# A change to a kernel

A Trainium2 kernel in raw Bass. Each change is traced through the code before it is run; then its result is given, and at the end why.

## The inputs

From the reference program:

~~~python
D_MODEL = 1024
BATCH = 1
SEQ = 256
DEPTH = 1
GDN_HEADS = 8
GDN_DK = 128
GDN_DV = 128
GDN_CONV = 4
GDN_CHUNK = 64
NSA_HEADS = 8
NSA_GROUPS = 2
NSA_DH = 128
CMP_BLOCK = 32
CMP_STRIDE = 16
CMP_HIDDEN = 256
SEL_BLOCK = 64
SEL_TOPN = 16
WINDOW = 512
NSA_Q_BLOCK = 32
FORCE_BONUS = 1000.0
REL_BUCKETS = 32
REL_MAX_DIST = 1024
FFN_HIDDEN = ((8 * D_MODEL + 3 * 256 - 1) // (3 * 256)) * 256
NORM_EPS = 1e-6
GDN_QK_W = GDN_HEADS * GDN_DK
GDN_V_W = GDN_HEADS * GDN_DV
NSA_W = NSA_HEADS * NSA_DH
NSA_KV_W = NSA_GROUPS * NSA_DH
IN_SPLITS = (GDN_QK_W, GDN_QK_W, GDN_V_W, GDN_V_W, GDN_HEADS, GDN_HEADS,
             NSA_W, 6 * NSA_KV_W, 3 * NSA_HEADS, 2 * D_MODEL)
IN_WIDTH = sum(IN_SPLITS)
kernel_name = "hybrid_gdn_nsa_gated_merge_swiglu"
_drawn_inputs = setup_inputs
def setup_inputs(seed: int = 0) -> dict:
    key = jax.random.key(seed)
    ks = jax.random.split(key, 21)
    L = DEPTH
    f32 = jnp.float32
    def nrm(k, shape, scale):
        return jax.random.normal(k, shape, f32) * scale
    dt = jnp.exp(jax.random.uniform(ks[5], (L, GDN_HEADS), f32, math.log(1e-3), math.log(1e-1)))
    return {
        "x": nrm(ks[0], (BATCH, SEQ, D_MODEL), 1.0),
        "norm1_w": 1.0 + nrm(ks[1], (L, D_MODEL), 0.02),
        "w_in": nrm(ks[2], (L, D_MODEL, IN_WIDTH), D_MODEL ** -0.5),
        "conv_w": nrm(ks[3], (L, GDN_CONV, 2 * GDN_QK_W + GDN_V_W), GDN_CONV ** -0.5),
        "a_log": jnp.log(jax.random.uniform(ks[4], (L, GDN_HEADS), f32, 1.0, 16.0)),
        "dt_bias": dt + jnp.log(-jnp.expm1(-dt)),
        "gdn_norm_w": 1.0 + nrm(ks[6], (L, GDN_DV), 0.02),
        "cmp_pe": nrm(ks[7], (L, 2, CMP_BLOCK, NSA_DH), 0.02),
        "cmp_w1": nrm(ks[8], (L, 2, CMP_BLOCK * NSA_DH, CMP_HIDDEN), (CMP_BLOCK * NSA_DH) ** -0.5),
        "cmp_w2": nrm(ks[9], (L, 2, CMP_HIDDEN, NSA_DH), CMP_HIDDEN ** -0.5),
        "q_norm_w": 1.0 + nrm(ks[10], (L, NSA_DH), 0.02),
        "k_norm_w": 1.0 + nrm(ks[11], (L, 3, NSA_DH), 0.02),
        "rel_bias": nrm(ks[12], (REL_BUCKETS, NSA_HEADS), 0.5),
        "w_proj_a": nrm(ks[13], (L, GDN_V_W, D_MODEL), GDN_V_W ** -0.5),
        "w_proj_b": nrm(ks[14], (L, NSA_W, D_MODEL), NSA_W ** -0.5),
        "w_out": nrm(ks[15], (L, D_MODEL, D_MODEL), D_MODEL ** -0.5),
        "norm2_w": 1.0 + nrm(ks[16], (L, D_MODEL), 0.02),
        "w_gate": nrm(ks[17], (L, D_MODEL, FFN_HIDDEN), D_MODEL ** -0.5),
        "w_up": nrm(ks[18], (L, D_MODEL, FFN_HIDDEN), D_MODEL ** -0.5),
        "w_down": nrm(ks[19], (L, FFN_HIDDEN, D_MODEL), FFN_HIDDEN ** -0.5),
    }
def setup_inputs(seed=0):
    import zlib
    import numpy as np
    out = dict(_drawn_inputs(seed))
    spreads = {}
    factors = {'norm1_w': 4.28,
     'gdn_norm_w': 8.0,
     'cmp_pe': 43.521,
     'q_norm_w': 8.0,
     'k_norm_w': 8.0,
     'norm2_w': 13.517,
     'rel_bias': 4.98}
    for name, (base, spread) in spreads.items():
        noise = np.random.default_rng([zlib.crc32(name.encode()), seed]).standard_normal(out[name].shape)
        drawn = base * np.exp(spread * noise) if base else spread * noise
        out[name] = jnp.asarray(drawn.astype(out[name].dtype))
    for name, factor in factors.items():
        out[name] = (out[name] * factor).astype(out[name].dtype)
    return out
~~~

## The kernel

This version passes the check below. Parts that the changes do not touch are left out, as marked.

~~~python
import math
from contextlib import ExitStack
import concourse.bass as bass
import numpy as np
from concourse import mybir
D_MODEL, SEQ = 1024, 256
HEADS, DH = 8, 128
GROUPS = 2
CMP_BLOCK, CMP_STRIDE, CMP_HIDDEN = 32, 16, 256
NCMP = SEQ // CMP_STRIDE - CMP_BLOCK // CMP_STRIDE + 1
CONV = 4
REL_BUCKETS, REL_MAX_DIST = 32, 1024
FFN = ((8 * D_MODEL + 3 * 256 - 1) // (3 * 256)) * 256
EPS = 1e-6
P = 128
TT = SEQ // P
KT = D_MODEL // P
CW = 256
# ... lines 19 to 28 left out
ROW_N1, ROW_N2, ROW_GDN, ROW_QN, ROW_KN, ROW_PE = 0, KT, 2 * KT, 2 * KT + 1, 2 * KT + 2, 2 * KT + 5
# ... lines 30 to 47 left out
AT = {k: n for n, k in enumerate(CHUNKS)}
# ... lines 49 to 65 left out
AHEAD = (AT["nq", 0], AT["nq", 2])
# ... lines 67 to 97 left out
UNITS = [(h, t) for h in range(HEADS) for t in range(TT)]
# ... lines 99 to 112 left out
LATE_IN_SLOT = (AT["wv", 0], AT["wv", 1], AT["gz", 0])
# ... lines 114 to 117 left out
def slot_splits(n):
    if n - 1 in TAIL:
        return []
    if n in EARLY_SPLIT:
        return [EARLY_SPLIT[n]]
    return [] if n + 1 in EARLY_SPLIT.values() else [n + 1]
# ... lines 124 to 133 left out
OUT_PIECES = [(0, slice(0, 512)), (0, slice(512, 1024)), (1, slice(0, 512)), (1, slice(512, 768)), (1, slice(768, 1024))]
# ... lines 135 to 140 left out
def hybrid_block(nc, x, norm1_w, w_in, conv_w, a_log, dt_bias, gdn_norm_w, cmp_pe, cmp_w1, cmp_w2,
# ... lines 142 to 146 left out
    with ctx:
        KB = 1024
# ... lines 149 to 179 left out
        x_sb = ar(0, "x_sb", (P, TT, D_MODEL))
        xn_sb = ar(1, "xn_sb", (P, TT, D_MODEL))
# ... lines 182 to 194 left out
        gu = [ar(2, f"gu{i}", (P, SEQ), off=(2 + i) * KB) for i in range(2)]
# ... lines 196 to 213 left out
        sc = [at(f"sc{i}", sc_at + i * 2 * KB, [P, 2, SEQ]) for i in range(2)]
# ... lines 215 to 244 left out
        col = {n: col_all[:, j] for j, n in enumerate(col_names)}
# ... lines 246 to 253 left out
        scol = {n: own("s_" + n, [P, 8]) for n in ("c", "d", "x", "nm", "se", "fac")}
        xs = own("xs", [P, TT, 3])
        kcT = own("kcT", [P, GROUPS, 32])
        ps = [ctx.enter_context(nc.psum_tensor(f"ps{i}", [P, 512], f32)) for i in range(8)]
# ... lines 258 to 261 left out
        def sem(name):
            return ctx.enter_context(nc.semaphore(name))
# ... lines 264 to 268 left out
        root_in, rstd_ready = sem("root_in"), sem("rstd_ready")
        roots = sem("roots")
        raw_early = [sem(f"raw_early{i}") for i in range(2)]
        rows_cum, sel_done, et_masked = sem("rows_cum"), sem("sel_done"), sem("et_masked")
# ... lines 273 to 279 stand in the diff
        csum_mm, csum_out, csum_tr = sem("csum_mm"), sem("csum_out"), sem("csum_tr")
        xres_in, out_done = sem("xres_in"), sem("out_done")
# ... lines 282 to 288 stand in the diff
        g_mm = sem("g_mm")
        g_out = [sem(f"g_out{i}") for i in range(GRING)]
# ... lines 291 to 301 left out
        nq_sq, nq_turned, nq_out = sem("nq_sq"), sem("nq_turned"), sem("nq_out")
        key_copied, key_in, key_n = sem("key_copied"), sem("key_in"), sem("key_n")
# ... lines 304 to 311 stand in the diff
        gside, uside = sem("gside"), sem("uside")
        mix_turned = sem("mix_turned")
        x1_rstd, rows_mm, rows_out, dn_last = sem("x1_rstd"), sem("rows_mm"), sem("rows_out"), sem("dn_last")
        x1_done, gsum_done, usum_done, sg_done, gu_done, g_hi_done, g_lo_done, fin = (sem(n) for n in (
            "x1_done", "gsum_done", "usum_done", "sg_done", "gu_done", "g_hi_done", "g_lo_done", "fin"))
# ... lines 317 to 322 left out
        def wait_bank(eng, n, t=0):
            kind, i = CHUNKS[n]
            if kind == "gu":
# ... lines 326 to 363 left out
        def tap(k, a, j):
            tile_no = {0: 8, 1: 0, 2: 16}[k // 4] + 2 * (k % 4) + a
# ... lines 366 to 373 left out
        def level_tiles(l):
            s = P // 2
            if l < LEVELS - 1:
                return [(slice(s * d, s * d + s),) * 2 for d in range(P // s)]
            return [(slice(0, P // 2), slice(P // 2, P))]
# ... lines 379 to 385 left out
        def pcol(name, b):
            return col[name][:, 2 * b:2 * b + 2, :].rearrange("p h t -> p (h t)")
        def wide_col(name, b):
            return pcol(name, b).unsqueeze(2).to_broadcast([P, 4, P])
# ... lines 390 to 397 stand in the diff
                    sp.dma_start(raw[n][:, k, :], chunk_source(n)[0][1][:, k, :]).then_inc(landed, 16)
            def load_chunk(n):
                m = RAW_BEFORE[n]
                if m is None and n in AHEAD:
                    sp.wait_ge(csum_mm, 2)
                if m is not None:
                    if m in SPLIT_NO:
                        sp.wait_ge(hi_done, SPLIT_NO[m] + 1)
                        wait_lo(sp, SPLIT_NO[m])
                    else:
                        sp.wait_ge(half_done, 2 * m + 2)
                for where, src in chunk_source(n):
                    r = raw[RAW_OF[n]]
                    dst = r[:, :, where] if where is not None else r[:].rearrange("p k c -> p (k c)").rearrange("p (k c) -> p k c", k=src.shape[1])
# ... lines 412 to 418 stand in the diff
            load_chunk(3)
            wi = w_in[0].rearrange("(k p) n -> p k n", p=P)
            sp.dma_start(wsm[:, :, 0:2 * HEADS], wi[:, :, GA:GA + 2 * HEADS]).then_inc(small_in, 16)
            sp.dma_start(wsm[:, :, 2 * HEADS:], wi[:, :, NGATE:NGATE + 3 * HEADS]).then_inc(small_in, 16)
            for n in range(4, len(CHUNKS)):
                load_chunk(n)
                if n == AT["gv", 2]:
                    sp.wait_ge(rows_cum, 1)
                    sp.dma_start(bass.AP(sub_a.tensor, 0, [[P, HEADS * TT], [1, P]]), gc_rows[:]).then_inc(rows_stored, 16)
                if n == AT["gv", 3]:
                    sp.wait_ge(rows_stored, 16)
                    sp.dma_start(ET[:], bass.AP(sub_a.tensor, 0, [[0, P], [P, HEADS * TT], [1, P]])).then_inc(rows_in, 16)
            for i, (t, c) in enumerate(OUT_PIECES):
                sp.wait_ge(fin, i + 1)
                sp.dma_start(out[0].rearrange("(t p) d -> p t d", p=P)[:, t, c], out_sb[:, t, c]).then_inc(out_done, 16)
            sp.wait_ge(out_done, 16 * len(OUT_PIECES))
        @block.gpsimd
        def _(pool):
# ... lines 437 to 442 left out
            pool.dma_start(rows_b[ROW_N2:ROW_N2 + KT, :], norm2_w[0].rearrange("(k p) -> k p", p=P)).then_inc(vec_in, 16)
# ... lines 444 to 519 left out
        def _(act):
            count = [0]
            def link(ins):
                count[0] += 1
                ins.then_inc(act_step, 1)
                act.wait_ge(act_step, count[0])
# ... lines 526 to 542 left out
                    act.wait_ge(half_done, 2 * SPLIT[s - NSPL] + 2)
                nc.scalar.activation(w_hi[s % NSPL][:], raw[RAW_OF[n]][:], ACT.Copy).then_inc(hi_done, 1)
            act.wait_ge(ones_set, 1)
# ... lines 546 to 555 stand in the diff
            nc.scalar.activation(cols_b[:, ROW_N1:ROW_N1 + KT], ps[7][:, P + ROW_N1:P + ROW_N1 + KT], ACT.Copy).then_inc(n1_cols, 1)
            act.wait_ge(raw_first, 16)
            nc.scalar.activation(w_hi[0][:, 0:2, :], raw[0][:, 0:2, :], ACT.Copy).then_inc(first_hi, 1)
            act.wait_ge(raw_second, 16)
            nc.scalar.activation(w_hi[0][:, 2:KT // 2, :], raw[0][:, 2:KT // 2, :], ACT.Copy).then_inc(first_hi, 1)
            for k in range(KT):
# ... lines 562 to 565 left out
                if k == 0:
                    act.wait_ge(n1_cols, 1)
                nc.scalar.activation(h_hi[:, k, :], ps[2 + k // 2][:, (k % 2) * SEQ:(k % 2 + 1) * SEQ], ACT.Copy,
                                     scale=cols_b[:, ROW_N1 + k:ROW_N1 + k + 1]).then_inc(h_hi_done, 1)
# ... lines 570 to 580 left out
            def small_logs():
                nc.scalar.activation(col["t0"][:], col["t0"][:], ACT.Ln, bias=ones[:, 0:1]).then_inc(pre_act, 1)
            def decay_factors():
# ... lines 584 to 587 left out
                nc.scalar.activation(gates[:], small[:, :, 2 * HEADS:], ACT.Tanh, scale=0.5).then_inc(pre_act, 1)
            def decays():
                for b in range(NB):
                    act.wait_ge(rows_diff, b + 1)
                    nc.scalar.activation(problems(ET, b), problems(ET, b), ACT.Exp, scale=-1.0).then_inc(et_ready, 1)
# ... lines 593 to 633 left out
            def evacuate_wide(n, t):
                kind, i = CHUNKS[n]
                j = i - 1 + t
                if kind == "nq":
# ... lines 638 to 643 left out
                    for q in range(4):
                        h = 2 * (i - 1) + q
                        nc.scalar.activation(sc[0][:, q // 2, q % 2 * P:(q % 2 + 1) * P], bank[:, q * P:(q + 1) * P], ACT.Square,
                                             accum_out=col["rn"][:, h, t:t + 1]).then_inc(nq_sq, 1)
# ... lines 648 to 710 left out
            def gdn(name, blocks):
                for b in blocks:
# ... lines 713 to 719 left out
                    elif name == "w0":
# ... lines 721 to 724 left out
                        nc.scalar.activation(problems(Db, b)[:, 1:4:2, :], b4[:, 2:4, :], ACT.Copy, scale=-1.0).then_inc(done, 1)
                    elif name == "v1":
# ... lines 727 to 730 left out
                        for hh in range(2):
                            h = 2 * b + hh
                            ins = nc.scalar.activation(problems(Db, b)[:, 2 * hh + 1, :], b4[:, 2 + hh, :], ACT.Copy,
                                                       scale=col["gl"][:, h, 1:2])
# ... lines 735 to 738 left out
                    elif name == "o1":
                        act.wait_ge(done, u // GRING + 1)
                        nc.scalar.activation(problems(kn, b), problems(kT, b), ACT.Square).then_inc(ss_ready, 1)
            def misc(m):
                if m in (TURN_KS, TURN_KW):
# ... lines 744 to 746 left out
                    nc.scalar.activation(dst, log_ps[:].rearrange("p (t g c) -> p t g c", t=TT, g=GROUPS), ACT.Copy,
                                         scale=wk[:, 1 + j:2 + j]).then_inc(m_out, 1)
                elif m == TURN_KC:
                    act.wait_ge(m_pe, m + 1)
                    act.wait_ge(ones_set, 3)
                    nc.scalar.activation(kcT[:, :, 0:NCMP], log_ps[:, 0:32].rearrange("p (g c) -> p g c", g=GROUPS)[:, :, 0:NCMP],
                                         ACT.Copy, scale=wk[:, 0:1]).then_inc(m_out, 1)
# ... lines 754 to 767 left out
                elif m == LOGITS_C:
                    act.wait_ge(m_pe, m + 1)
                    act.wait_ge(key_n, 1)
                    nc.scalar.activation(sc[0][:].rearrange("p a c -> p (a c)"), log_ps[:], ACT.Copy).then_inc(m_out, 1)
                elif m == TURN_PC:
                    act.wait_ge(m_pe, m + 1)
                    nc.scalar.activation(pcT[:], log_ps[:].rearrange("p (a c) -> p a c", a=2 * TT), ACT.Copy).then_inc(m_out, 1)
            def hidden(c):
# ... lines 776 to 789 stand in the diff
                    act.wait_ge(t_mm, j + 1)
                    if j >= 2:
                        act.wait_ge(v_mm, j - 1)
                    nb = 2 * (t + 1)
                    nc.scalar.activation(pt[j % 2][:, 0:nb, :], pt_ps[:].rearrange("p (a c) -> p a c", a=4)[:, 0:nb, :], ACT.Copy).then_inc(t_out, 1)
                if i >= 3:
                    j = i - 3
# ... lines 797 to 802 stand in the diff
                    nc.scalar.activation(h_hi[:, k, :], ps[2 + k // 2][:, (k % 2) * SEQ:(k % 2 + 1) * SEQ], ACT.Copy,
                                         scale=cols_b[:, ROW_N2 + k:ROW_N2 + k + 1]).then_inc(h_hi_done, 1)
            for n in range(len(CHUNKS) + 1):
# ... lines 806 to 808 left out
                else:
                    conv_phase = n <= FIRST_STAGE_SLOT
                    if not conv_phase and n != AT["gu", 1]:
# ... lines 812 to 814 left out
                    if n + 1 < len(CHUNKS) and n not in LATE_IN_SLOT:
                        for m in slot_splits(n):
# ... lines 817 to 842 left out
                for half in range(2):
# ... lines 844 to 864 left out
                    for b in SPLIT_YA.get((n, half), []):
                        u = stage_use("ot", b)
                        act.wait_ge(g_mm, u + 1)
                        nc.scalar.activation(ya_hi[:, 2 * b:2 * b + 2, :].rearrange("p k c -> p (k c)"), gdn_ps[u % GRING][:], ACT.Copy,
                                             scale=zw[:]).then_inc(ya_hi_done, 1)
# ... lines 870 to 881 left out
        def _(dve):
            count = [0]
            def link(ins):
                count[0] += 1
                ins.then_inc(dve_step, 1)
                dve.wait_ge(dve_step, count[0])
# ... lines 888 to 892 left out
            def split_lo(n):
                if n not in SPLIT_NO:
                    return
                if n == 2:
                    split_lo_halves(n)
                    return
                s = SPLIT_NO[n]
                dve.wait_ge(raw_in[RAW_OF[n]], 16 * loads_before(n))
                dve.wait_ge(hi_done, s + 1)
                nc.vector.tensor_tensor(w_lo[s % NSPL][:], raw[RAW_OF[n]][:], w_hi[s % NSPL][:].bitcast(f32),
                                        ALU.subtract).then_inc(lo_done, 1)
            def rsqrt(y, xx, u, done=None):
# ... lines 905 to 911 left out
                link(nc.vector.scalar_tensor_tensor(u, u, -10.0 / 3.0, u, ALU.add, ALU.mult))
                last = nc.vector.scalar_tensor_tensor(y, u, 5.0, y, ALU.add, ALU.mult)
# ... lines 914 to 917 left out
            def radicand(dst, sums, scale, eps, after=1.0):
                return nc.vector.tensor_scalar(dst, sums, scale * RSQ_C / after ** 2, eps * RSQ_C / after ** 2, ALU.mult, ALU.add)
            def h_low(before, row, tiles=range(KT)):
                for k in tiles:
                    dve.wait_ge(h_hi_done, before + 2 * (k // 2) + 2)
                    nc.vector.scalar_tensor_tensor(h_lo[:, k, :], ps[2 + k // 2][:, (k % 2) * SEQ:(k % 2 + 1) * SEQ],
                                                   cols_b[:, row + k:row + k + 1], h_hi[:, k, :].bitcast(f32),
# ... lines 925 to 937 stand in the diff
                dve.wait_ge(roots, t + 1)
                link(nc.vector.reciprocal(y, root))
                link(nc.vector.scalar_tensor_tensor(part, square, y, y, ALU.mult, ALU.mult))
                link(nc.vector.scalar_tensor_tensor(part, part, -10.0 / 3.0, part, ALU.add, ALU.mult))
                nc.vector.scalar_tensor_tensor(y, part, 5.0, y, ALU.add, ALU.mult).then_inc(rstd_ready, 1)
            def scale_x(t, c):
# ... lines 944 to 954 stand in the diff
            dve.wait_ge(n1_cols, 1)
            for q in range(2):
# ... lines 957 to 959 left out
                h_low(0, ROW_N1, (2 * q, 2 * q + 1))
            h_low(0, ROW_N1, range(KT // 2, KT))
            split_lo_halves(1)
            dve.wait_ge(pre_pe, 3)
            link(nc.vector.tensor_copy(cols_b[:, ROW_N2:], ps[7][:, P + ROW_N2:P + NROWS]))
# ... lines 965 to 970 left out
            def small_columns():
# ... lines 972 to 977 left out
                nc.vector.tensor_tensor(col["t0"][:], col["t1"][:], col["t2"][:], ALU.min).then_inc(cols_ready, 1)
                link(nc.vector.tensor_scalar(col["t1"][:], col["t1"][:], 0.0, None, ALU.max))
            def small_gates():
                dve.wait_ge(pre_act, 2)
                link(nc.vector.tensor_tensor(col["t1"][:], col["t1"][:], col["t0"][:], ALU.add))
                nc.vector.scalar_tensor_tensor(col["g"][:], col["t1"][:], -1.0, par[:, 0, :].unsqueeze(2).to_broadcast([P, HEADS, TT]), ALU.mult, ALU.mult).then_inc(pre_dve, 1)
            def decay_factors():
# ... lines 985 to 987 left out
                nc.vector.tensor_tensor(col["gl"][:].rearrange("p h t -> p (h t)"), ps[7][:, 400:416],
                                        col["gc"][:].rearrange("p h t -> p (h t)"), ALU.subtract).then_inc(cols_ready, 1)
            def stage_columns():
                dve.wait_ge(pre_act, 3)
                link(nc.vector.tensor_scalar(col["beta"][:], col["beta"][:], 0.5, 0.5, ALU.mult, ALU.add))
                nc.vector.tensor_tensor(col["gl"][:, :, 1], col["eg"][:, :, 1], col["rq"][:, :, 1], ALU.mult).then_inc(stage_cols, 1)
                link(nc.vector.tensor_tensor(col["beta"][:], col["beta"][:], col["rk"][:], ALU.mult))
                nc.vector.scalar_tensor_tensor(col["nbeta"][:], col["beta"][:], -1.0, col["rk"][:], ALU.mult, ALU.mult).then_inc(stage_cols, 1)
                nc.vector.scalar_tensor_tensor(col["nk"][:], col["t1"][:], 1.0 / RSQ_C, col["rk"][:], ALU.mult, ALU.mult)
                nc.vector.tensor_tensor(col["kf"][:, :, 0], col["kf"][:, :, 0], col["rk"][:, :, 0], ALU.mult)
                nc.vector.tensor_copy(col["kf"][:, :, 1], col["eg"][:, :, 1]).then_inc(stage_cols, 1)
# ... lines 999 to 1132 left out
            def misc(m):
                if m == W2_K:
                    dve.wait_ge(m_pe, m + 1)
                    link(nc.vector.tensor_copy(kc[:].rearrange("p g d -> p (g d)"), log_ps[0:NCMP, 0:GROUPS * DH]))
                    for g in range(GROUPS):
                        link(nc.vector.tensor_tensor_reduce(sc[1][0:NCMP, 0, 0:DH], kc[:, g, :], kc[:, g, :], 1.0, 0.0, ALU.mult, ALU.add,
                                                            accum_out=scol["d"][0:NCMP, g:g + 1]))
                    link(radicand(scol["d"][0:NCMP, 2:4], scol["d"][0:NCMP, 0:2], 1.0 / DH, EPS))
                    rsqrt(scol["d"][0:NCMP, 4:6], scol["d"][0:NCMP, 2:4], scol["d"][0:NCMP, 6:8])
                    nc.vector.tensor_tensor(kc[:], kc[:], scol["d"][0:NCMP, 4:6].unsqueeze(2).to_broadcast([NCMP, GROUPS, DH]), ALU.mult).then_inc(m_out, 1)
                elif m == TURN_LC:
                    dve.wait_ge(m_pe, m + 1)
                    dve.wait_ge(bias_in, 64)
                    lg = log_ps[:].rearrange("p (b c n) -> p b c n", b=2 * TT, c=4)
# ... lines 1147 to 1153 left out
                        link(nc.vector.tensor_tensor(pc[:, b, :, 0:k], lg[:, b, :, 0:k], of_head(col["rn"], a, t).unsqueeze(2).to_broadcast([P, 4, k]), ALU.mult))
# ... lines 1155 to 1163 left out
            def add_oc(b):
                dve.wait_ge(oc_out, 2)
                dve.wait_ge(v_out, 4 * b + 4)
                o = nqT[:, 2 * b:2 * b + 2, :].rearrange("p h c -> p (h c)")
                nc.vector.tensor_tensor(o, o, oc[:, b, :], ALU.add).then_inc(oc_added, 1)
# ... lines 1169 to 1180 left out
            def unit(i):
                if i < len(UNITS):
                    h, t = UNITS[i]
                    w = P * (t + 1)
                    dve.wait_ge(l_mm, i + 1)
                    if i >= 3:
                        dve.wait_ge(t_mm, i - 2)
# ... lines 1188 to 1194 stand in the diff
                    h, t = UNITS[j]
                    w = P * (t + 1)
                    dve.wait_ge(e_done, 2 * j + 2)
                    c2 = slice(2 * (j % 3), 2 * (j % 3) + 2)
                    link(nc.vector.reciprocal(scol["fac"][:, c2], scol["se"][:, c2]))
                    nc.vector.tensor_tensor(scol["fac"][:, c2], scol["fac"][:, c2], gates[:, t, 3 * h + 1:3 * h + 3], ALU.mult).then_inc(fac_ready, 1)
                    dve.wait_ge(fac_ready, j + 1)
                    nc.vector.tensor_tensor(sc[j % 3][:, :, 0:w], sc[j % 3][:, :, 0:w], scol["fac"][:, c2].unsqueeze(2).to_broadcast([P, 2, w]),
                                            ALU.mult).then_inc(p_done, 1)
            def evacuate(n, steps="ab"):
                kind, i = CHUNKS[n]
                if kind == "gu" and "a" in steps:
                    dve.wait_ge(gside, i + 1)
                    link(nc.vector.tensor_tensor(gsum[i % 2][:], gsum[i % 2][:], gu_banks(i)[0][:, 0:SEQ], ALU.add))
                    if i == 0:
                        dve.wait_ge(uside, i + 1)
                        nc.vector.tensor_tensor(usum[i % 2][:], usum[i % 2][:], gu_banks(i)[1][:, 0:SEQ], ALU.add).then_inc(usum_done, 1)
                        dve.wait_ge(rows_out, 1)
                    nc.vector.tensor_tensor(gsum[i % 2][:], gsum[i % 2][:], rstd_rows[:], ALU.mult).then_inc(gsum_done, 1)
                    if i > 0:
                        dve.wait_ge(uside, i + 1)
                        nc.vector.tensor_tensor(usum[i % 2][:], usum[i % 2][:], gu_banks(i)[1][:, 0:SEQ], ALU.add).then_inc(usum_done, 1)
                if kind == "gu" and "b" in steps:
# ... lines 1218 to 1221 left out
                    nc.vector.tensor_tensor(gu[i % 2][:], sg[i % 2][:], usum[i % 2][:], ALU.mult).then_inc(gu_done, 1)
# ... lines 1223 to 1230 left out
                if kind == "wo":
                    dve.wait_ge(half_done, 2 * n + 2)
                    dve.wait_ge(xres_in, 16)
                    nc.vector.tensor_tensor(x1[:, :, i * CW:(i + 1) * CW], x1[:, :, i * CW:(i + 1) * CW], bank, ALU.add).then_inc(x1_done, 1)
            def evacuate_wide(n, t):
# ... lines 1236 to 1240 left out
                if kind == "gz":
                    dve.wait_ge(zt, j + 1)
                    nc.vector.scalar_tensor_tensor(zs[:, t, c], gate, 1.0, bank, ALU.add, ALU.mult).then_inc(zs_done, 1)
                elif kind == "pa":
                    dve.wait_ge(mg_done, j + 1)
                    dve.wait_ge(half_done, 2 * n + 1 + t)
                    nc.vector.scalar_tensor_tensor(mix[:, t, c], mix[:, t, c], 1.0, bank, ALU.add, ALU.mult).then_inc(pa_done, 1)
                elif kind == "pb":
# ... lines 1249 to 1252 left out
                    nc.vector.scalar_tensor_tensor(pmix[:], gate, 1.0, bank, ALU.add, ALU.mult).then_inc(pb_read, 1)
                    dve.wait_ge(pb_read, j + 1)
                    nc.vector.tensor_tensor(mix[:, t, c], mix[:, t, c], pmix[:], ALU.add).then_inc(mix_done, 1)
                elif kind == "wo":
                    dve.wait_ge(half_done, 2 * n + 1 + t)
                    dve.wait_ge(xres_in, 16)
                    nc.vector.tensor_tensor(x1[:, t, c], x1[:, t, c], bank, ALU.add).then_inc(x1_done, 1)
# ... lines 1260 to 1265 left out
            def evacuate_late(n):
                kind, i = CHUNKS[n]
                if kind == "gu":
                    dve.wait_ge(g_hi_done, i + 1)
                    nc.vector.tensor_tensor(g_lo[i % 4][:], gu[i % 2][:], g_hi[i % 4][:].bitcast(f32), ALU.subtract).then_inc(g_lo_done, 1)
            for n in range(len(CHUNKS) + 1):
                kind, _ = CHUNKS[n] if n < len(CHUNKS) else (None, 0)
                if n > 0:
                    if n > FIRST_STAGE_SLOT and n != AT["gu", 1]:
# ... lines 1275 to 1289 stand in the diff
                    if n == AT["gu", 0]:
                        dve.wait_ge(xss, TT + 3 * TT)
                        link(nc.vector.tensor_reduce(scol["x"][:, 0:2], xs[:], AX.X, ALU.add))
                        link(radicand(scol["x"][:, 2:4], scol["x"][:, 0:2], 1.0 / D_MODEL, EPS))
                        rsqrt(scol["x"][:, 4:6], scol["x"][:, 2:4], scol["x"][:, 6:8], x1_rstd)
# ... lines 1295 to 1298 left out
                if n == 5:
                    small_gates()
                    nc.vector.tensor_reduce(sel4[:], ident[:].rearrange("p (a m) -> p m a", m=32), AX.X, ALU.add).then_inc(sel_done, 1)
# ... lines 1302 to 1307 left out
                if n == 7:
                    dve.wait_ge(csum_tr, 1)
                    radicand(by_chunk("t1"), of_heads(ps[6]), 1.0, EPS).then_inc(rk_ready, 1)
                if n == 11:
# ... lines 1312 to 1314 left out
                    rsqrt(two("rk"), two("t1"), two("rn"), rq_ready)
                    dve.wait_ge(rq_ready, 1)
                for half in range(2):
# ... lines 1318 to 1324 left out
                    if half == 1 and n in LATE_IN_SLOT:
                        for m in slot_splits(n):
                            split_lo(m)
                    if (n, half) == (AT["wv", 0], 1):
# ... lines 1329 to 1334 stand in the diff
                        turn_inverse(5)
                    if (n, half) in SOLVES:
                        solve_diagonal(SOLVES[n, half])
                    if half == 1 and n - 1 in (AT["cmpk", 3], AT["cmpv", 3]):
                        hidden(0 if n - 1 == AT["cmpk", 3] else 1)
                    if half == 0:
                        if n == AT["wv", 1]:
                            f = lambda n: col[n][:].rearrange("p h t -> p (h t)")
                            dve.wait_ge(nq_sq, 16)
                            link(radicand(f("t1"), f("rn"), 1.0 / DH, EPS))
                            rsqrt(f("rn"), f("t1"), f("t2"), rn_ready)
# ... lines 1346 to 1365 left out
                    if (n, half) == (AT["mga", 0], 0):
                        split_lo(n + 1)
                    if half == 1 and n in TAIL and n != AT["gz", 3]:
                        split_lo(n + 2)
# ... lines 1370 to 1373 left out
                if n == AT["mgb", 0]:
                    add_oc(NB - 1)
                    for b in range(NB):
# ... lines 1377 to 1383 stand in the diff
                bank = ps[4 + 2 * t + c.start // 512][:, c.start % 512:(c.stop - 1) % 512 + 1]
                nc.vector.scalar_tensor_tensor(out_sb[:, t, c], bank, scol["x"][:, 4 + t:5 + t], x1[:, t, c], ALU.mult, ALU.add).then_inc(fin, 1)
        @block.tensor
        def _(pe):
            def three(pairs, bank, lhs, rhs, start, stop):
                (lh, ll), (rh, rl) = pairs
                pe.matmul(bank, lhs(lh), rhs(rh), start=start, stop=False)
                pe.matmul(bank, lhs(lh), rhs(rl), start=False, stop=False)
                return pe.matmul(bank, lhs(ll), rhs(rh), start=False, stop=stop)
# ... lines 1393 to 1410 left out
            for t in range(TT):
                for c in range(2):
                    if (t, c) == (0, 1):
                        pe.wait_ge(xn_late, 1)
                    else:
                        pe.wait_ge(xn_done, 1 + t + t * c)
                    to_channels(xn_sb, range(c * KT // 2, (c + 1) * KT // 2), tr_ready if t == TT - 1 else None, (t,))
            def row_columns():
                pe.wait_ge(n1_cols, 1)
# ... lines 1420 to 1430 left out
            def decay_columns():
# ... lines 1432 to 1437 left out
                pe.matmul(ps[7][0:HEADS * TT, 0:P], col["g"][:].rearrange("p h t -> p (h t)"), upper[:], start=True, stop=True).then_inc(pre_pe, 1)
            def half_chunk(n, half):
# ... lines 1440 to 1459 left out
                if kind in ("cmpk", "cmpv"):
# ... lines 1461 to 1467 left out
                    for j in range(KT):
                        g = 32 * (j % 4)
                        last = pe.matmul(ps[6][g:g + 32, 0:CW], flat[:, i * KT + j, :], raw[RAW_OF[n]][:, j, :],
# ... lines 1471 to 1473 left out
                elif kind == "dn":
                    h2, l2 = (w[:].rearrange("p k c -> p (k c)").rearrange("p (k c) -> p k c", k=2) for w in (hi, lo))
                    tile_no = 2 * i + half
                    pe.wait_ge(g_hi_done, tile_no + 1)
                    pe.wait_ge(g_lo_done, tile_no + 1)
# ... lines 1479 to 1488 stand in the diff
                    def row_tiles(part, tiles):
                        for k in tiles:
# ... lines 1491 to 1674 left out
            def misc(m):
# ... lines 1676 to 1710 left out
                elif m in (TURN_LC, TURN_PC):
                    for b in range(2 * TT):
                        src = sc[0][:].rearrange("p a c -> p (a c)")[:, b * P:(b + 1) * P] if m == TURN_LC else pc[:, b].rearrange("p c n -> p (c n)")
                        last = transpose(log_ps[:, b * P:(b + 1) * P], src)
                last.then_inc(m_pe, 1)
            def unit(i):
                if i < len(UNITS):
# ... lines 1718 to 1724 stand in the diff
                        last = pe.matmul(log_ps[:, a * SEQ:a * SEQ + w], nqT[:, h, t * P:(t + 1) * P], keys[:, h // 4, 0:w], start=True, stop=True)
                    last.then_inc(l_mm, 1)
                if 2 <= i < len(UNITS) + 2:
                    j = i - 2
                    h, t = UNITS[j]
                    pe.wait_ge(p_done, j + 1)
                    if j >= 1:
                        pe.wait_ge(t_out, j)
                    for a in range(2):
                        for k in range(t + 1):
                            o = (a * (t + 1) + k) * P
                            last = transpose(pt_ps[:, o:o + P], sc[j % 3][:, a, k * P:(k + 1) * P])
                    last.then_inc(t_mm, 1)
                if i >= 3:
# ... lines 1739 to 1741 left out
                    pe.wait_ge(t_out, j + 1)
                    if j >= 1:
                        pe.wait_ge(v_out, j)
# ... lines 1745 to 1750 left out
                    last.then_inc(v_mm, 1)
# ... lines 1752 to 1824 left out
~~~

## The check

Each version is built for the chip and then run in the instruction-level simulator with its race detector on. The run must end, and the outputs must be finite and agree with the reference within bounds. A version can fail by a data race, a semaphore race, a deadlock, NaN or inf, wrong values, a read of memory that it has not written, or a refusal by the build. The simulator fills memory that was never written with NaN and refuses most reads of bytes that still belong to an earlier tile.

## Change 1, to the kernel above

~~~diff
--- before.py
+++ after.py
@@ -273,7 +273,7 @@
         rows_stored, rows_in, rows_diff = sem("rows_stored"), sem("rows_in"), sem("rows_diff")
         half_done = sem("half_done")
         copied = sem("copied")
-        x_tile = [sem(f"x_tile{t}") for t in range(TT)]
+        x_part = [sem(f"x_part{i}") for i in range(2 * TT)]
         n1_in, bias_far, bias_set = sem("n1_in"), sem("bias_far"), sem("bias_set")
         vec_in, ident_in, const_in, levels_in, small_in, misc_in = sem("vec_in"), sem("ident_in"), sem("const_in"), sem("levels_in"), sem("small_in"), sem("misc_in")
         bias_out, bias_in = sem("bias_out"), sem("bias_in")
@@ -282,7 +282,7 @@
         ones_set, d_init = sem("ones_set"), sem("d_init")
         dve_step, act_step = sem("dve_step"), sem("act_step")
         pre_pe, pre_dve, pre_act = sem("pre_pe"), sem("pre_dve"), sem("pre_act")
-        xss, xn_done, xn_late, n1_cols = sem("xss"), sem("xn_done"), sem("xn_late"), sem("n1_cols")
+        xss, x_eps, xn_done, xn_late, n1_cols = sem("xss"), sem("x_eps"), sem("xn_done"), sem("xn_late"), sem("n1_cols")
         tr_ready, h_hi_done, h_lo_done = sem("tr_ready"), sem("h_hi_done"), sem("h_lo_done")
         conv_acc, conv_done, conv_sq = (sem(n) for n in ("conv_acc", "conv_done", "conv_sq"))
         cols_ready, rk_ready, rq_ready, rn_ready = sem("cols_ready"), sem("rk_ready"), sem("rq_ready"), sem("rn_ready")
@@ -304,8 +304,8 @@
         flat_done = sem("flat_done")
         m_pe, m_out = sem("m_pe"), sem("m_out")
         hid_raw, hid_mm, hid_th, hid_done, pc_s, pc_e = (sem(n) for n in ("hid_raw", "hid_mm", "hid_th", "hid_done", "pc_s", "pc_e"))
-        l_mm, s_done, e_done, p_done, t_mm, t_out, v_mm, v_out = (sem(n) for n in (
-            "l_mm", "s_done", "e_done", "p_done", "t_mm", "t_out", "v_mm", "v_out"))
+        l_mm, l_read, s_done, e_done, p_done, t_mm, t_out, v_mm, v_out = (sem(n) for n in (
+            "l_mm", "l_read", "s_done", "e_done", "p_done", "t_mm", "t_out", "v_mm", "v_out"))
         ya_hi_done, ya_lo_done, yb_hi_done, yb_lo_done = (sem(n) for n in ("ya_hi_done", "ya_lo_done", "yb_hi_done", "yb_lo_done"))
         mg_done, pa_done, pb_read, mix_done, mix_hi_done, mix_lo_done = (sem(n) for n in (
             "mg_done", "pa_done", "pb_read", "mix_done", "mix_hi_done", "mix_lo_done"))
@@ -390,8 +390,9 @@
         block = ctx.enter_context(nc.Block())
         @block.sync
         def _(sp):
-            for t in range(TT):
-                sp.dma_start(x_sb[:, t, :], x[0, t * P:(t + 1) * P, :]).then_inc(x_tile[t], 16)
+            for i in range(2 * TT):
+                t, c = i // 2, slice(i % 2 * 512, i % 2 * 512 + 512)
+                sp.dma_start(x_sb[:, t, c], x[0, t * P:(t + 1) * P, c]).then_inc(x_part[i], 16)
             sp.dma_start(ident[:], c_ident).then_inc(ident_in, 16)
             def load_halves(n):
                 for k, landed in ((slice(0, KT // 2), raw_early[n - 1]), (slice(KT // 2, KT), raw_in[n])):
@@ -412,7 +413,7 @@
                     sp.dma_start(dst, src).then_inc(raw_in[RAW_OF[n]], 16)
             for k, landed in ((slice(0, 2), raw_first), (slice(2, KT // 2), raw_second), (slice(KT // 2, KT), raw_in[0])):
                 sp.dma_start(raw[0][:, k, :], chunk_source(0)[0][1][:, k, :]).then_inc(landed, 16)
-            sp.wait_ge(x_tile[1], 16)
+            sp.wait_ge(x_part[3], 16)
             load_halves(1)
             load_halves(2)
             sp.dma_start(upper[:], c_upper).then_inc(const_in, 16)
@@ -546,10 +547,13 @@
             nc.scalar.activation(warm[:], ones[:, 0:1], ACT.Sqrt)
             act.wait_ge(root_in, 1)
             nc.scalar.activation(scol["x"][:, 4:5], scol["x"][:, 0:1], ACT.Sqrt).then_inc(roots, 1)
-            act.wait_ge(x_tile[1], 16)
-            nc.scalar.activation(xn_sb[:, 1, :], x_sb[:, 1, :], ACT.Square, accum_out=scol["c"][:, 2:3]).then_inc(xss, 1)
-            act.wait_ge(root_in, 2)
-            nc.scalar.activation(scol["x"][:, 5:6], scol["x"][:, 1:2], ACT.Sqrt).then_inc(roots, 1)
+            for i in (2, 3):
+                act.wait_ge(x_part[i], 16)
+                c = slice(i % 2 * 512, i % 2 * 512 + 512)
+                nc.scalar.activation(xn_sb[:, 1, c], x_sb[:, 1, c], ACT.Square, accum_out=scol["c"][:, 1 + i:2 + i]).then_inc(xss, 1)
+            act.wait_ge(xss, 2)
+            act.wait_ge(x_eps, 1)
+            nc.scalar.activation(scol["x"][:, 5:6], scol["c"][:, 4:5], ACT.Sqrt, bias=scol["d"][:, 0:1], scale=64.0 / 9.0 / D_MODEL).then_inc(roots, 1)
             act.wait_ge(rstd_ready, 1)
             nc.scalar.activation(xn_sb[:, 0, 512:], x_sb[:, 0, 512:], ACT.Copy, scale=scol["x"][:, 2:3]).then_inc(xn_late, 1)
             act.wait_ge(pre_pe, 1)
@@ -776,14 +780,6 @@
                 act.wait_ge(hid_mm, c + 1)
                 nc.scalar.activation(hid[:, c, :, :].rearrange("p a m -> p (a m)"), ps[6][:, CW:CW + 64], ACT.Tanh, scale=0.5).then_inc(hid_th, 1)
             def unit(i):
-                if i < len(UNITS):
-                    h, t = UNITS[i]
-                    w = P * (t + 1)
-                    act.wait_ge(s_done, i + 1)
-                    for a in range(2):
-                        nc.scalar.activation(sc[i % 3][:, a, 0:w], sc[i % 3][:, a, 0:w], ACT.Exp,
-                                             bias=scol["nm"][:, 2 * (i % 3) + a:2 * (i % 3) + a + 1],
-                                             accum_out=scol["se"][:, 2 * (i % 3) + a:2 * (i % 3) + a + 1]).then_inc(e_done, 1)
                 if 2 <= i < len(UNITS) + 2:
                     j = i - 2
                     h, t = UNITS[j]
@@ -797,6 +793,14 @@
                     h, t = UNITS[j]
                     act.wait_ge(v_mm, j + 1)
                     nc.scalar.activation(nqT[:, h, t * P:(t + 1) * P], pv_ps[:, 0:P], ACT.Copy).then_inc(v_out, 1)
+                if i < len(UNITS):
+                    h, t = UNITS[i]
+                    w = P * (t + 1)
+                    act.wait_ge(s_done, i + 1)
+                    for a in range(2):
+                        nc.scalar.activation(sc[i % 3][:, a, 0:w], sc[i % 3][:, a, 0:w], ACT.Exp,
+                                             bias=scol["nm"][:, 2 * (i % 3) + a:2 * (i % 3) + a + 1],
+                                             accum_out=scol["se"][:, 2 * (i % 3) + a:2 * (i % 3) + a + 1]).then_inc(e_done, 1)
             def second_norm(i):
                 act.wait_ge(tr_ready, 4 + i + 1)
                 for k in (2 * i, 2 * i + 1):
@@ -925,13 +929,13 @@
                                                    ALU.mult, ALU.subtract).then_inc(h_lo_done, 1)
             nc.vector.memset(cin[0][:, :, 0:3], 0.0)
             nc.vector.memset(cin[1][:, :, 0:3], 0.0).then_inc(pre_dve, 1)
-            dve.wait_ge(x_tile[0], 16)
-            nc.vector.tensor_tensor_reduce(xn_sb[:, 0, :], x_sb[:, 0, :], x_sb[:, 0, :], 1.0, 0.0, ALU.mult, ALU.add,
-                                           accum_out=scol["c"][:, 1:2]).then_inc(xss, 1)
-            dve.wait_ge(xss, 1)
-            def mean_square(t):
-                nc.vector.tensor_scalar(scol["x"][:, t:t + 1], scol["c"][:, t + 1:t + 2], 64.0 / 9.0 / D_MODEL, 64.0 / 9.0 * EPS,
-                                        ALU.mult, ALU.add).then_inc(root_in, 1)
+            for i in range(2):
+                dve.wait_ge(x_part[i], 16)
+                c = slice(i * 512, i * 512 + 512)
+                link(nc.vector.tensor_tensor_reduce(xn_sb[:, 0, c], x_sb[:, 0, c], x_sb[:, 0, c], 1.0, 0.0, ALU.mult, ALU.add,
+                                                    accum_out=scol["c"][:, 1 + i:2 + i]))
+                if i == 0:
+                    link(nc.vector.tensor_scalar(scol["d"][:, 1:2], scol["c"][:, 1:2], 64.0 / 9.0 / D_MODEL, 64.0 / 9.0 * EPS, ALU.mult, ALU.add))
             def one_over_root(t):
                 square, root, part = (scol["x"][:, c + t:c + t + 1] for c in (0, 4, 6))
                 y = scol["x"][:, 2 + t:3 + t]
@@ -944,11 +948,14 @@
                 dve.wait_ge(rstd_ready, t + 1)
                 nc.vector.tensor_scalar(xn_sb[:, t, 512 * c:512 * c + 512], x_sb[:, t, 512 * c:512 * c + 512],
                                         scol["x"][:, 2 + t:3 + t], None, ALU.mult).then_inc(xn_done, 1)
-            mean_square(0)
+            nc.vector.tensor_scalar(scol["x"][:, 0:1], scol["c"][:, 2:3], 64.0 / 9.0 / D_MODEL, scol["d"][:, 1:2], ALU.mult, ALU.add).then_inc(root_in, 1)
             one_over_root(0)
-            dve.wait_ge(xss, TT)
-            mean_square(1)
             scale_x(0, 0)
+            dve.wait_ge(xss, 1)
+            nc.vector.tensor_scalar(scol["d"][:, 0:1], scol["c"][:, 3:4], 64.0 / 9.0 / D_MODEL, 64.0 / 9.0 * EPS, ALU.mult, ALU.add).then_inc(x_eps, 1)
+            dve.wait_ge(x_eps, 1)
+            dve.wait_ge(xss, 2)
+            link(nc.vector.tensor_scalar(scol["x"][:, 1:2], scol["c"][:, 4:5], 64.0 / 9.0 / D_MODEL, scol["d"][:, 0:1], ALU.mult, ALU.add))
             one_over_root(1)
             scale_x(1, 0)
             scale_x(1, 1)
@@ -1188,7 +1195,8 @@
                     s = sc[i % 3][:, :, 0:w]
                     lg = log_ps[:].rearrange("p (a c) -> p a c", a=2)[:, :, 0:w]
                     bg = bias_g[:, h, SEQ - w:SEQ].unsqueeze(1).to_broadcast([P, 2, w])
-                    link(nc.vector.scalar_tensor_tensor(s, lg, col["rn"][:, h, t:t + 1], bg, ALU.mult, ALU.add))
+                    nc.vector.scalar_tensor_tensor(s, lg, col["rn"][:, h, t:t + 1], bg, ALU.mult, ALU.add).then_inc(l_read, 1)
+                    dve.wait_ge(l_read, i + 1)
                     nc.vector.tensor_reduce(scol["nm"][:, 2 * (i % 3):2 * (i % 3) + 2], s, AX.X, ALU.max, negate=True).then_inc(s_done, 1)
                 if 1 <= i <= len(UNITS):
                     j = i - 1
@@ -1275,15 +1283,15 @@
                         evacuate(n - 1, "a" if n in GU_OPENING else "ab")
                     if CHUNKS[n - 1] in LAST_OF_KIND:
                         evacuate_late(n - 1)
+                    if n == AT["gu", 0]:
+                        h_low(KT, ROW_N2, (KT - 2, KT - 1))
                     if n + 1 < len(CHUNKS):
-                        for m in () if n in LATE_IN_SLOT else slot_splits(n):
+                        for m in () if n in LATE_IN_SLOT or n == AT["cmpk", 0] else slot_splits(n):
                             split_lo(m)
                     if n == AT["gu", 1]:
                         evacuate(n - 1)
                     elif n in GU_OPENING:
                         evacuate(n - 1, "b")
-                    if n == AT["gu", 0]:
-                        h_low(KT, ROW_N2, (KT - 2, KT - 1))
                     if CHUNKS[n - 1][0] == "wo" and n < AT["gu", 0]:
                         i = CHUNKS[n - 1][1]
                         h_low(KT, ROW_N2, ((), range(4), (4, 5))[i])
@@ -1329,6 +1337,8 @@
                         turn_inverse(4)
                     for name, blocks in slot_stages(n, half):
                         gdn(name, blocks)
+                    if (n, half) == (AT["cmpk", 0], 1):
+                        split_lo(AHEAD[0])
                     if (n, half) == SOFTMAX_C_END:
                         softmax_c()
                     if (n, half) == (AT["wv", 1], 0):
@@ -1377,7 +1387,7 @@
                         dve.wait_ge(yb_hi_done, b + 1)
                         nc.vector.tensor_tensor(yb_lo[:, 2 * b:2 * b + 2, :], nqT[:, 2 * b:2 * b + 2, :], yb_hi[:, 2 * b:2 * b + 2, :].bitcast(f32), ALU.subtract).then_inc(yb_lo_done, 1)
             for i, (t, c) in enumerate(OUT_PIECES):
-                if i < 3:
+                if i < len(OUT_PIECES) - 1:
                     dve.wait_ge(dn_last, i + 1)
                 else:
                     dve.wait_ge(half_done, 2 * len(CHUNKS))
@@ -1479,10 +1489,17 @@
                     gh, gl = g_hi[tile_no % 4], g_lo[tile_no % 4]
                     for t in range(TT):
                         for c in range(2):
+                            if tile_no == FFN // P - 1 and (t, c) == (TT - 1, 1):
+                                for d in (slice(0, CW), slice(CW, 2 * CW)):
+                                    last = three(((gh, gl), (h2, l2)), ps[4 + 2 * t + c][:, d],
+                                                 lambda a: a[:, t * P:(t + 1) * P], lambda a: a[:, half, c * 512 + d.start:c * 512 + d.stop], False, d.start > 0)
+                                    if d.start == 0:
+                                        last.then_inc(dn_last, 1)
+                                continue
                             last = three(((gh, gl), (h2, l2)), ps[4 + 2 * t + c][:],
                                          lambda a: a[:, t * P:(t + 1) * P], lambda a: a[:, half, c * 512:(c + 1) * 512],
                                          tile_no == 0, tile_no == FFN // P - 1)
-                            if tile_no == FFN // P - 1 and (t, c) != (TT - 1, 1):
+                            if tile_no == FFN // P - 1:
                                 last.then_inc(dn_last, 1)
                 elif kind == "gu":
                     banks = gu_banks(i)
@@ -1718,7 +1735,7 @@
                     h, t = UNITS[i]
                     w = P * (t + 1)
                     if i >= 1:
-                        pe.wait_ge(s_done, i)
+                        pe.wait_ge(l_read, i)
                     else:
                         pe.wait_ge(m_out, TURN_KW + 1)
                     for a, keys in enumerate((ksT, kwT)):
~~~

### Trace

1. The diff in order.
- `x_tile[2]` becomes `x_part[4]`; new semaphores `x_eps` and `l_read`.
- SP loads x in four pieces of 512 columns, then waits on `x_part[3]`.
- ACT squares tile 1 in two halves into `scol["c"]` columns 3 and 4, then takes Sqrt with bias `scol["d"][:, 0:1]`.
- ACT `unit` does its Exp last.
- DVE squares tile 0 in two halves (`scol["c"]` 1 and 2), with the partial mean of tile 0 in `scol["d"]` 1 and that of tile 1 in 0.
- DVE `unit` increments `l_read` after the read of `log_ps`; PE waits on it instead of `s_done`.
- At slot gu0, `h_low` moves ahead of the splits.
- At slot cmpk0, the DVE split moves to half 1.
- The final DVE loop waits `dn_last` for four pieces, not three; PE splits its last down-projection output in ps[7] into two 256-column halves.

2. Start, tile 0. DVE waits `x_part[0]` and writes c1, linked. d1 = c1·k + eps·64/9 is linked. It then waits `x_part[1]` and writes c2, linked. Then `scol["x"][:, 0:1]` is formed from c2 and d1, and `root_in` becomes 1. ACT takes the root into x4 and `roots` becomes 1. `one_over_root(0)` waits that and writes x2. Every operand is written before it is read, and each accumulator read follows a `link`.

3. Start, tile 1. Is `xss` still counted correctly? The DVE increment is gone and ACT now gives two. DVE waits 1, then 2; ACT waits 2 on its own halves. The later `dve.wait_ge(xss, TT + 3 * TT)` wants 8: the total from this phase is still 2. d0 is written after `xss` 1, and `x_eps` releases ACT, which reads c4 and d0. DVE forms x1 by itself from the same c4 and d0, and then waits `roots` 2. ACT needs `x_eps`, which DVE gives after `scale_x(0, 0)`; that needs only `roots` 1, which ACT gave earlier in its stream. There is no cycle.

4. Scratch in `xn_sb`. ACT's squares write `xn_sb[:, 1, :]` and DVE's `scale_x(1, ·)` overwrites it after `xss` 2. ACT's write of `xn_sb[:, 0, 512:]` follows `rstd_ready` 1, after DVE's two linked reduces. PE's waits on `xn_done` (1, 2, 3) and `xn_late` keep their meaning. Later `scol["d"]` use in `W2_K` is by DVE, after `roots` 2 has shown ACT's read of d0 finished.

5. `unit`, i = 0: PE writes logits after `m_out`; DVE reads them, `l_read` = 1, `s_done` = 1; ACT does Exp 0. For i = 1, PE waits `l_read` 1. Does anything else still read `log_ps` after that increment? The reduction reads `s` in SBUF, so the increment sits on the last reader and the wait is enough.

6. `unit`, i = 5, for the reordered ACT: it first waits `t_mm` 4. PE gives that in its unit 5, after logits 5 (`l_read` 5 from DVE unit 4) and `p_done` 4. DVE gives `p_done` 4 in unit 4, needing `e_done` 8, from ACT's unit 3. Then ACT waits `v_mm` 3, which PE gives after `t_out` 3 from ACT's unit 4 and `v_out` 2, also from unit 4. Exp 5 waits `s_done` 6; DVE unit 5 needs `l_mm` 6 and `t_mm` 3, both given without Exp 5. At i = 16, 17 and 18 there is no Exp, only the drain. `sc`, `nm` and `se` rotate by three, and DVE's `t_mm` i-2 wait protects `sc[i % 3]`. The order is free of a cycle.

7. gu0 slot: `h_low(KT, ROW_N2, (6, 7))` wants `h_hi_done` 8 + 6 + 2 = 16. That comes from ACT's `second_norm(3)`, fed by PE transposes of x1, which DVE's evacuation of the preceding wo chunk (the line before) feeds. Can those wait on the split that now comes later? The PE and ACT lines of that slot are partly left out; the printed ACT split waits only on `half_done` of an older chunk. Nothing printed makes a cycle.

8. cmpk0 slot: the head split is skipped and `split_lo(AHEAD[0])` runs in half 1. Whether `slot_splits(AT["cmpk", 0])` is exactly that chunk rests on `EARLY_SPLIT`, which is left out. cmpk matmuls use `raw` directly, so PE in that slot needs no w_lo of nq0. SP's reload of that raw buffer is for a later chunk and merely waits longer.

9. The down-projection end. FFN = 2816, so tile_no runs 0 to 21. At tile 21, PE visits (0,0), (0,1), (1,0), with `last.then_inc(dn_last, 1)` each: 1, 2, 3, in ps[4], ps[5], ps[6]. At (1,1) it loops `for d in (slice(0, CW), slice(CW, 2 * CW))` into `ps[4 + 2 * t + c][:, d]`, ps[7]. The first half is three matmuls to columns 0:256; the last raises `dn_last` to 4. The second half follows directly, three matmuls to columns 256:512 of ps[7], without any wait between. start=False throughout, so no written bits are cleared and the sums stay right.

10. The reader. `OUT_PIECES[3]` is (1, 512:768). DVE passes `dve.wait_ge(dn_last, 4)` and reads `ps[4 + 2 + 1][:, 0:256]`, ps[7], all 128 partitions. Is there an edge from PE's second half to that read, or back? The wait at 4 covers only the first half; the old condition `i < 3` sent this piece to `half_done` at its full count, which came after all writes. PE waits on nothing from DVE between the halves. Columns differ, but ps[7] is [P, 512] fp32, 2048 bytes per partition, exactly one bank. The Trainium skill's PSUM page says that a TensorE write and a VectorE read in one bank and quadrant at once raise a collision even at disjoint columns, and that guarding must be by bank and quadrant. Here all four quadrants coincide.

11. Does the final piece add anything? Index 4 waits `half_done` at 2·len(CHUNKS), as before, and PE is then finished. The kernel's own `h_low` waits `before + 2 * (k // 2) + 2`, both tiles of a bank, before DVE reads it while ACT evacuates, which is the care missing at ps[7].

12. Weighing: the start and `unit` edits close on their semaphores. The unordered pair is PE's writes to ps[7][:, 256:512] and DVE's read of ps[7][:, 0:256], which no semaphore separates on any schedule. The expected first failure is a bank conflict reported at the output stage.

Verdict before the run: it fails with a data race (chance of passing: 8 in 100).

### Result

The version failed with a data race.

~~~text
PsumBankConflict: PSUM bank conflict (core 0): DVE READ(ps7) and the earlier PE WRITE(ps7) both use PSUM bank 7, partitions 0-31, and nothing orders them: the earlier instruction is PE instruction #3130 and engine DVE is only synchronized with PE instructions through #3127.
Prior Instruction I-6830 :  PE Matmult out=[dt.float32@ps7_set+256:[[512, 128], [1, 256]]] in=[dt.float32r@w_hi0_52_set+1792:[[2048, 128], [1, 256]], dt.float32r@g_lo1_110_set+128:[[256, 128], [1, 128]]] start_tensor_calc=False stop_tensor_calc=True tile_size=(128, 128) tile_position=(0, 0)  update:S[half_done]++1
Current Instruction I-3066 : DVE TensorScalarPtr wait:S[dn_last]>=4 out=[dt.float32@out_sb_113_set+1536:[[2048, 128], [1, 256]]] in=[dt.float32@ps7_set:[[512, 128], [1, 256]], dt.float32@s_x_168_set+5:[[8, 128], [1, 1]], dt.float32@x1_94_set+1536:[[2048, 128], [1, 256]]] op0=AluOpType.mult reverse0=False op1=AluOpType.add reverse1=False apply_transpose=False is_tensor_scalar_addr=False is_scalar_tensor_tensor=True is_tensor_tensor_scan=False negate_second_output=False  update:S[fin]++1
~~~

## Trying a fix

Step 10 found it: DVE's `dn_last` >= 4 synchronizes it with PE only through #3127, while #3130, PE's last write to ps7 columns 256:512, is unordered. The widened `if` is the fault; piece 3 must wait for the whole bank, which `half_done` counts.

~~~diff
--- before.py
+++ after.py
@@ -1388,5 +1388,5 @@
                         nc.vector.tensor_tensor(yb_lo[:, 2 * b:2 * b + 2, :], nqT[:, 2 * b:2 * b + 2, :], yb_hi[:, 2 * b:2 * b + 2, :].bitcast(f32), ALU.subtract).then_inc(yb_lo_done, 1)
             for i, (t, c) in enumerate(OUT_PIECES):
-                if i < len(OUT_PIECES) - 1:
+                if i < 3:
                     dve.wait_ge(dn_last, i + 1)
                 else:
~~~

Pieces 3 and 4 now both read ps7 after the full `half_done` count, which PE's last matmul raises. Pieces 0 to 2 keep one finished bank each: ps4, ps5, ps6. The fourth `dn_last` increment comes after the three counted ones on PE, so no wait miscounts it. The split matmuls stay. The conflict came at the output stage, so little is left to hide a second fault. Chance of passing: 93 in 100.

The patched version passed the check.

The run confirms that sending piece 3 back to `half_done` removes the conflict in the simulator; the patched version was not run on a chip. The patch cures the fault. It gives up piece 3's early read during PE's last three matmuls, a small part of the change. The 256-column split stays, but no printed wait uses the fourth `dn_last` increment any more.

## Why change 1 failed

The deciding rule, from the Trainium skill's PSUM page, goes by bank and 32-partition quadrant: disjoint columns of ps7 do not make a TensorE write and a VectorE read independent. Before the change, piece 3 waited for the full `half_done` count, which came after every write to that bank.

A chip would be exposed too: that page measured TensorE writes against VectorE accesses at disjoint columns of one bank and quadrant as `PSUM_COLLISION`, status 1004, with colliding reads mostly wrong. Whether the accesses overlap in time here: not run.

The trace in hindsight. The prediction was right; steps 9 and 10 decided it. Steps 7 and 8 rested on left-out lines (PE and ACT work of the gu0 slot, `EARLY_SPLIT`). The patched version keeps the start, `unit`, gu0 and cmpk0 edits, so the simulator pass settles those doubts for the checker.

To carry over. When a matmul output is split by columns so that a reader on another engine may start early, check whether the remaining columns lie in the same PSUM bank and 32-partition quadrant, and whether the reader's wait covers their writes too.
